# A change to a kernel

A Trainium2 kernel in raw Bass. Each change is traced through the code before it is run; then its result is given, and at the end why.

## The inputs

From the reference program:

~~~python
D_MODEL = 1024
BATCH = 1
SEQ = 256
DEPTH = 1
D_MIX = D_MODEL
ATT_WIDTH = D_MIX // 2
POOL_WIDTH = D_MIX - ATT_WIDTH
HEAD_DIM = 64
N_HEADS = ATT_WIDTH // HEAD_DIM
IDX_HEADS = 4
IDX_DIM = 64
IDX_ROPE_DIM = 32
INDEX_TOPK = 256
POOL_WINDOWS = (2, 4, 8, 16)
N_POOL_GROUPS = len(POOL_WINDOWS)
POOL_CH = POOL_WIDTH // N_POOL_GROUPS
D_FF = 2816
ROPE_THETA = 10000.0
NORM_EPS = 1e-6
Q_BLOCK = 128
IN_SPLITS = (ATT_WIDTH, ATT_WIDTH, ATT_WIDTH, IDX_HEADS * IDX_DIM, IDX_DIM, IDX_HEADS, POOL_WIDTH)
IN_COLS = sum(IN_SPLITS)
CHUNK = 128
A_WIDTH = D_MODEL
A_HEADS = 8
A_HEAD_DIM = A_WIDTH // A_HEADS
B_WIDTH = D_MODEL
B_GROUPS = 16
B_GROUP_DIM = B_WIDTH // B_GROUPS
CONV_WIDTH = 3
D_FF_2 = ((8 * D_MODEL // 3 + 127) // 128) * 128
N_IN = 2 * A_WIDTH + 3 * B_WIDTH + 2 * D_MODEL
EPS = 1e-6
_drawn_inputs = setup_inputs
def setup_inputs(seed=0):
    out = dict(first_inputs(seed))
    for name, value in second_inputs(seed + 1).items():
        if name != "x":
            out[name + "_2"] = value
    return out
def setup_inputs(seed=0):
    import zlib
    import numpy as np
    out = dict(_drawn_inputs(seed))
    spreads = {}
    factors = {'ffn1_norm': 2.995,
     'q_norm': 8.0,
     'k_norm': 8.0,
     'ffn2_norm': 6.077,
     'sgu_norm_2': 36.528,
     'sgu_b_2': 33.128,
     'ffn2_norm_2': 29.32,
     'pool_scale': 3.932,
     'ffn1_norm_2': 8.0,
     'mix_norm_2': 4.77}
    for name, (base, spread) in spreads.items():
        noise = np.random.default_rng([zlib.crc32(name.encode()), seed]).standard_normal(out[name].shape)
        drawn = base * np.exp(spread * noise) if base else spread * noise
        out[name] = __import__('jax').numpy.asarray(drawn.astype(out[name].dtype))
    for name, factor in factors.items():
        out[name] = (out[name] * factor).astype(out[name].dtype)
    return out
~~~

## The kernel

This version passes the check below. Parts that the changes do not touch are left out, as marked.

~~~python
from contextlib import ExitStack
import numpy as np
import concourse.bass as bass
from concourse import mybir
F32 = mybir.dt.float32
F32R = mybir.dt.float32r
BF16 = mybir.dt.bfloat16
ALU = mybir.AluOpType
ACT = mybir.ActivationFunctionType
AX = mybir.AxisListType
P = 128
D = 1024
S = 256
KC = D // P
TT = S // P
FF = 2816
FC = FF // P
HEADS, HD = 8, 64
ATT = HEADS * HD
PAIRS = ATT // P
IH, ID, IROT = 4, 64, 32
TOPK = 64
POOLS = (2, 4, 8, 16)
THETA = 10000.0
EPS = 1e-6
SGU_HEADS = 8
CONV = 3
BW = 1024
HALF = BW // 2
RING = 4
IDX_W = IH * ID + ID + IH
IDX_K = BW // IDX_W
IDX_B = -(-KC // IDX_K)
TOK_K = BW // 512
TOK_B = KC // TOK_K
FFN_B = 3 * FC
UP_B = 2 * FC
LEAD = 6
LOOPED = FC - LEAD
MIX1_B = 4 * TOK_B + IDX_B + KC
CONV_B, GATE_B = 3 * KC, 4 * KC
MIX2_B = 2 * TOK_B + CONV_B + KC + GATE_B + KC
START = np.cumsum([0, FFN_B, MIX1_B, FFN_B, FFN_B, MIX2_B, FFN_B]).tolist()
BLOCKS = START[-1]
X_NEW = np.cumsum([0, KC, 4, KC, KC, 4, KC]).tolist()
COLS = {"ffn1": 0, "mix": 8, "ffn2": 16, "ffn1_2": 24, "mix_2": 32, "ffn2_2": 40, "final": 48, "sgu": 56,
        "conv": 64, "pool": 88}
NCOLS = 92
PHASE_GAIN = ["ffn1", "mix", "ffn2", "ffn1_2", "mix_2", "ffn2_2", "final"]
C_COS, C_SIN, C_ICOS, C_ISIN, C_ID, C_BAND = 0, 128, 256, 288, 320, 448
NCONST = 448 + 2 * 4 * 256
UNSEL, NEG, MASKED = -3.0e38, -2.0e38, -1.0e30
def build(nc, stream, x_in, cols_in, rows_in, const_in, sgu_w_in, pool_w_in, out):
    ctx = ExitStack()
    with ctx:
        def sb(name, shape, dt=F32):
            return ctx.enter_context(nc.sbuf_tensor(name, shape, dt))
        def sem(name):
            return ctx.enter_context(nc.semaphore(name))
        w_raw = sb("w_raw", [P, RING, BW])
        w_hi = sb("w_hi", [P, RING, BW], F32R)
        w_lo = sb("w_lo", [P, RING, BW], F32R)
# ... lines 63 to 134 left out
        pair = [ctx.enter_context(nc.psum_tensor(f"pair{i}", [P, 2, 512], F32)) for i in range(4)]
        bank = [pair[i // 2][:, i % 2, :] for i in range(8)]
        ident = const[:, C_ID:C_ID + P]
        def acc(m):
            return bank[m // 2][:, (m % 2) * S:(m % 2 + 1) * S]
        arrived = [sem(f"arrived{i}") for i in range(RING)]
        half_arrived = [sem(f"half_arrived{i}") for i in range(2)]
        half_hi_done = sem("half_hi_done")
        half_split = sem("half_split")
        w_hi_done = sem("w_hi_done")
        w_split = sem("w_split")
        w_used = sem("w_used")
        x_loaded = [sem(f"x_loaded{c}") for c in range(4)]
        cols_loaded = sem("cols_loaded")
        const_loaded = sem("const_loaded")
        rows_loaded = sem("rows_loaded")
        sgu_loaded = sem("sgu_loaded")
        pool_loaded = sem("pool_loaded")
        spare_set = sem("spare_set")
# ... lines 154 to 249 left out
        diagonal_done = sem("diagonal_done")
        spread_done = sem("spread_done")
        stored = sem("stored")
        block = ctx.enter_context(nc.Block())
        @block.sync
        def _(sp):
            for n in range(2):
                sp.dma_start(w_raw[:, n, 0:HALF], stream[n, :, 0:HALF]).then_inc(half_arrived[n], 16)
            for n in range(2):
                sp.dma_start(w_raw[:, n, HALF:BW], stream[n, :, HALF:BW]).then_inc(arrived[n], 16)
            for c in range(2, 4):
                sp.dma_start(x[:, 2 * c:2 * c + 2, :], x_in[:, 2 * c:2 * c + 2, :]).then_inc(x_loaded[c], 16)
            for n in range(2, RING):
                sp.dma_start(w_raw[:, n, :], stream[n]).then_inc(arrived[n], 16)
            with sp.Fori(1, BLOCKS // RING) as i:
                for j in range(RING):
                    sp.wait_ge(w_split, RING * i + (j - RING + 1))
                    sp.dma_start(w_raw[:, j, :],
                                 stream[bass.ds(RING * i + j, 1), :, :].rearrange("a p c -> p (a c)")
                                 ).then_inc(arrived[j], 16)
            for n in range(BLOCKS // RING * RING, BLOCKS):
                sp.wait_ge(w_split, n - RING + 1)
                sp.dma_start(w_raw[:, n % RING, :], stream[n]).then_inc(arrived[n % RING], 16)
            for c in range(4):
                sp.wait_ge(out_ready, c + 1)
                sp.dma_start(out[:, 2 * c:2 * c + 2, :], x_sq[:, 2 * c:2 * c + 2, :]).then_inc(stored, 16)
            sp.wait_ge(stored, 64)
        @block.gpsimd
        def _(pool):
# ... lines 279 to 281 left out
            def add_squares(p):
                for k in range(1, KC):
                    pool.wait_ge(x_sq_done, KC * p + k + 1)
                    if k > 1:
                        pool.wait_ge(x_sq_added, (KC - 1) * p + k - 1)
                    nc.gpsimd.tensor_tensor(x_sq[:, 0, :], x_sq[:, 0, :], x_sq[:, k, :], ALU.add).then_inc(x_sq_added, 1)
            def hidden_lo(e):
                for f in range(FC):
                    pool.wait_ge(hid_hi_done, FC * e + f + 1)
                    nc.gpsimd.tensor_tensor(hid_lo[:, f, :], hid_b[:, f % 2, :], hid_hi[:, f, :].bitcast(F32),
                                            ALU.subtract).then_inc(hid_split, 1)
            add_squares(0)
            pool.dma_start(const[:], const_in).then_inc(const_loaded, 16)
# ... lines 295 to 315 left out
            def terms_together(a):
                pool.wait_ge(qk_sin, 4 * (a + 1))
                pool.wait_ge(qk_cos, 2 * (a + 1))
                for t in range(TT):
                    nc.gpsimd.tensor_tensor(qk_b[:, 2 * a + t, :], qk_b[:, 2 * a + t, :], qk_a[:, 2 * a + t, :],
                                            ALU.add).then_inc(qk_roped, 1)
# ... lines 322 to 328 left out
            def conv_lo(m):
                pool.wait_ge(yb_hi_done, m + 1)
                nc.gpsimd.tensor_tensor(yb_lo[:, m, :], conv_y, yb_hi[:, m, :].bitcast(F32), ALU.subtract).then_inc(yb_split, 1)
            def scale_gate_b(m):
                pool.wait_ge(gb_added, m + 1)
                nc.gpsimd.tensor_tensor(gb_s, gb_s, rstd[:], ALU.mult).then_inc(gb_scaled, 1)
# ... lines 335 to 347 left out
            for m in range(KC):
                pool.wait_ge(mix_hi_done, 4 + HEADS + m + 1)
                nc.gpsimd.tensor_tensor(mix_lo[:, m, :], merged, mix_hi[:, m, :].bitcast(F32), ALU.subtract).then_inc(mix_split, 1)
            add_squares(5)
            hidden_lo(3)
        @block.scalar
        def _(act):
            def split(n, i=0, per=0):
                if n >= BLOCKS:
                    return
                slot = n % RING
                act.wait_ge(arrived[slot], 16 * (n // RING + 1) + 16 * (per // RING) * i)
                if n >= RING:
                    act.wait_ge(w_used, n - RING + 1 + per * i)
                nc.scalar.activation(w_hi[:, slot, :], w_raw[:, slot, :], ACT.Copy).then_inc(w_hi_done, 1)
            def square(p, k):
                nc.scalar.activation(x_sq[:, k, :], x[:, k, :], ACT.Square).then_inc(x_sq_done, 1)
            def input_hi(p, k):
                g = COLS[PHASE_GAIN[p]] + k
                nc.scalar.activation(x_hi[:, k, :], x[:, k, :], ACT.Identity, scale=cols[:, g:g + 1]).then_inc(x_hi_done, 1)
            def gained(k):
                g = COLS["final"] + k
                nc.scalar.activation(x[:, k, :], x[:, k, :], ACT.Identity, scale=cols[:, g:g + 1]).then_inc(x_gained, 1)
            def first_input():
                for c in range(4):
                    act.wait_ge(x_loaded[c], 16)
                    input_hi(0, 2 * c)
                    input_hi(0, 2 * c + 1)
                    if c == 1:
                        for n in range(2):
                            act.wait_ge(arrived[n], 16)
                            nc.scalar.activation(w_hi[:, n, HALF:BW], w_raw[:, n, HALF:BW], ACT.Copy).then_inc(w_hi_done, 1)
                    if 1 <= c < 3:
                        square(0, 2 * c - 2)
                        square(0, 2 * c - 1)
                split(2)
                for k in range(4, KC):
                    square(0, k)
            def paired_input(p):
                for c in range(4):
                    act.wait_ge(x_new, X_NEW[p - 1] + c + 1)
                    input_hi(p, 2 * c)
                    input_hi(p, 2 * c + 1)
                    if 1 <= c < 3:
                        square(p, 2 * c - 2)
                        square(p, 2 * c - 1)
                split(START[p] + 2)
                for k in range(4, KC):
                    square(p, k)
            def rms_root(p):
                act.wait_ge(ms_done, p + 1)
                nc.scalar.activation(root[:], ms[:], ACT.Sqrt).then_inc(root_done, 1)
            def ffn(e, n0, p):
                for b in range(3, 8):
                    split(n0 + b)
                rms_root(p)
                def fetch(f, j, i=0):
                    act.wait_ge(w_used, n0 + 2 * f + 2 + 8 * i)
                    nc.scalar.activation(low_s[:], pair[j][:, :, S:2 * S], ACT.Copy).then_inc(low_copied, 1)
                def gate(f):
                    act.wait_ge(gate_scaled, FC * e + 1 + f)
                    nc.scalar.activation(silu, gate_s, ACT.Silu).then_inc(silu_done, 1)
                def hidden(f, i=0):
                    act.wait_ge(hid_done, FC * e + 1 + f + 4 * i)
                    nc.scalar.activation(hid_hi[:, bass.ds(4 * i + f, 1), :], hid_b[:, f % 2, :].unsqueeze(1),
                                         ACT.Copy).then_inc(hid_hi_done, 1)
                def step(f, i=0):
                    fetch(f - 2, f % 4, i)
                    hidden(f - 3, i)
                    split(n0 + 2 * f + 2, i, 8)
                    gate(4 * i + (f - 2))
                    split(n0 + 2 * f + 3, i, 8)
                fetch(0, 2)
                split(n0 + 8)
                gate(0)
                fetch(1, 3)
                hidden(0)
                split(n0 + 9)
                gate(1)
                for f in range(4, LEAD):
                    step(f)
                with act.Fori(0, LOOPED // 4) as i:
                    for j in range(4):
                        step(LEAD + j, i)
                fetch(FC - 2, FC % 4)
                hidden(FC - 3)
                split(n0 + UP_B + 2)
                gate(FC - 2)
                fetch(FC - 1, (FC + 1) % 4)
                hidden(FC - 2)
                gate(FC - 1)
                split(n0 + UP_B + 3)
                hidden(FC - 1)
                def output(m):
                    act.wait_ge(x_new, X_NEW[p] + m + 1)
                    if p < 5:
                        input_hi(p + 1, m)
                    square(p + 1, m)
                    if p == 5:
                        act.wait_ge(x_sq_done, KC * 6 + m + 1)
                        gained(m)
                if p == 5:
                    act.wait_ge(spare_set, 1)
                    nc.scalar.activation(spare[:], zeros[:, 0:1], ACT.Sqrt).then_inc(spare_set, 1)
                for b in range(1, FC):
                    split(n0 + UP_B + b + 3)
                    for m in range(KC - 1):
                        if DOWN_LAST[m] == b - 1:
                            output(m)
                output(KC - 1)
            def attention_mixer(n0, p):
# ... lines 459 to 463 left out
                def tokens_out(dst, src, used, done):
                    act.wait_ge(w_used, n0 + used)
                    for t in range(TT):
                        nc.scalar.activation(dst[t], src[t], ACT.Identity, scale=r_col[:, t:t + 1]).then_inc(done, 1)
                def token_squares(a):
                    act.wait_ge(qk_cos, 2 * a + 2)
                    act.wait_ge(qk_sin, 4 * a + 4)
                    for t in range(TT):
                        nc.scalar.activation(q_tok[:, 2 * a + t, :], bank[4 + 2 * a + t][:, :], ACT.Square,
                                             scale=r_col[:, t:t + 1]).then_inc(qk_sq, 1)
# ... lines 474 to 492 left out
                act.wait_ge(idx_T, 1)
                nc.scalar.activation(qiT[:].rearrange("p c s -> p (c s)"), bank[6][:, :], ACT.Copy).then_inc(idx_T_copied, 1)
                nc.scalar.activation(kiT[:], bank[7][:, 0:S], ACT.Copy).then_inc(idx_T_copied, 1)
                split(n0 + 16)
                split(n0 + 17)
# ... lines 498 to 507 left out
                for g in range(4):
                    act.wait_ge(pool_mean, g // 2 + 1)
                    nc.scalar.activation(pool_in[:, g, :], bank[2 + g // 2][:, (g % 2) * S:(g % 2 + 1) * S],
                                         ACT.Copy).then_inc(pool_mean_copied, 1)
                split(n0 + 20)
                for g in range(4):
# ... lines 514 to 521 left out
                for b in range(4):
                    act.wait_ge(qk_T, b + 1)
                    nc.scalar.activation((qT, kT)[b // 2][:, 2 * (b % 2):2 * (b % 2) + 2, :],
                                         bank[(6, 7, 4, 5)[b]][:].rearrange("p (c s) -> p c s", c=2),
                                         ACT.Copy).then_inc(qk_T_copied, 1)
                for s in range(1, HEADS + 4):
                    if s >= 4:
# ... lines 529 to 531 left out
                        nc.scalar.activation(mix_hi[lo:lo + HD, hd // 2, :], bank[7][lo:lo + HD, 0:S],
                                             ACT.Copy).then_inc(mix_hi_done, 1)
                    if 3 <= s <= HEADS + 2:
                        hd = s - 3
# ... lines 536 to 538 left out
                        nc.scalar.activation(probT[:, hd % 2, :], bank[6][:, 0:3 * P],
                                             ACT.Copy).then_inc(probT_copied, 1)
                    if s <= HEADS:
                        hd = s - 1
# ... lines 543 to 552 left out
            def gated_mixer(n0, p):
# ... lines 554 to 570 left out
                def high_gate_b(m):
                    act.wait_ge(w_used, n0 + 8 + 3 * m + 3)
                    nc.scalar.activation(gb_low, bank[4 * (m % 2) + 2][:, S:2 * S], ACT.Copy).then_inc(gb_copied, 1)
                def first_tap(m):
                    act.wait_ge(conv_read, m + 1)
                    nc.scalar.activation(conv_a, conv_in[:, 0:S], ACT.Identity,
                                         scale=cols[:, COLS["conv"] + m:COLS["conv"] + m + 1]).then_inc(tap_done, 1)
                def conv_hi(m):
                    act.wait_ge(conv_done, m + 1)
                    nc.scalar.activation(yb_hi[:, m, :], conv_y, ACT.Copy).then_inc(yb_hi_done, 1)
                for m in range(KC):
                    b = n0 + 8 + 3 * m
# ... lines 583 to 587 left out
                    act.wait_ge(w_used, b + 2)
                    nc.scalar.activation(low_s[:], pair[2 * (m % 2)][:, :, S:2 * S], ACT.Copy).then_inc(cx_copied, 1)
                    if m:
                        conv_hi(m - 1)
# ... lines 592 to 600 left out
                def u_act(m):
                    act.wait_ge(u_scaled, m + 1)
                    nc.scalar.activation(u_s[:, m, :], u_s[:, m, :], ACT.Gelu_apprx_tanh).then_inc(u_gelu, 1)
                def ya_part(m):
                    act.wait_ge(ya_done, m + 1)
                    nc.scalar.activation(ya_hi[:, m, :], u_s[:, m, :], ACT.Copy).then_inc(ya_hi_done, 1)
                for m in range(3):
                    u_act(m)
# ... lines 609 to 626 left out
                for m in range(KC):
# ... lines 628 to 630 left out
                    act.wait_ge(w_used, b + 2)
                    nc.scalar.activation(low_s[:], pair[j][:, :, S:2 * S], ACT.Copy).then_inc(gates_copied, 1)
                    split(b + 5)
                    act.wait_ge(gates_scaled, m + 1)
                    nc.scalar.activation(sig, gates, ACT.Sigmoid).then_inc(sig_done, 1)
                    split(b + 6)
                    act.wait_ge(w_used, b + 4)
                    nc.scalar.activation(hid_b[:], pair[j + 1][:, :, S:2 * S], ACT.Copy).then_inc(y_copied, 1)
                    split(b + 7)
                    act.wait_ge(merged_done, m + 1)
                    nc.scalar.activation(mix_hi[:, m, :], merged, ACT.Copy).then_inc(mix_hi_done, 1)
                for b in range(76, 82):
                    split(n0 + b)
            act.dma_start(x[:, 0:2, :], x_in[:, 0:2, :]).then_inc(x_loaded[0], 16)
            act.dma_start(cols[:], cols_in).then_inc(cols_loaded, 16)
            act.dma_start(x[:, 2:4, :], x_in[:, 2:4, :]).then_inc(x_loaded[1], 16)
            act.wait_ge(filled, 1)
            nc.scalar.activation(spare[:], zeros[:, 0:1], ACT.Copy).then_inc(spare_set, 1)
            for n in range(2):
                act.wait_ge(half_arrived[n], 16)
                nc.scalar.activation(w_hi[:, n, 0:HALF], w_raw[:, n, 0:HALF], ACT.Copy).then_inc(half_hi_done, 1)
            act.wait_ge(cols_loaded, 16)
            first_input()
            ffn(0, START[0], 0)
            attention_mixer(START[1], 1)
            paired_input(2)
            ffn(1, START[2], 2)
            ffn(2, START[3], 3)
# ... lines 659 to 664 left out
        def _(dve):
            steps = [0]
            def step(ins):
                steps[0] += 1
                ins.then_inc(dve_step, 1)
                dve.wait_ge(dve_step, steps[0])
            def split(n, i=0, per=0):
                if n >= BLOCKS:
                    return
                slot = n % RING
                dve.wait_ge(w_hi_done, n + 1 + per * i)
                nc.vector.tensor_tensor(w_lo[:, slot, :], w_raw[:, slot, :], w_hi[:, slot, :].bitcast(F32),
                                        ALU.subtract).then_inc(w_split, 1)
            def input_lo(p, k):
                g = COLS[PHASE_GAIN[p]]
                dve.wait_ge(x_hi_done, 8 * p + k + 1)
                nc.vector.scalar_tensor_tensor(x_lo[:, k, :], x[:, k, :], cols[:, g + k:g + k + 1],
                                               x_hi[:, k, :].bitcast(F32), ALU.mult, ALU.subtract).then_inc(x_split, 1)
            def residual(p):
                for c in range(4):
                    if c < 3:
                        dve.wait_ge(acc_done, 3 * (p // 3) + c + 1)
                    else:
                        dve.wait_ge(w_used, START[p + 1])
                    two = x[:, 2 * c:2 * c + 2, :].rearrange("p a s -> p (a s)")
                    nc.vector.tensor_tensor(two, bank[c][:, :], two, ALU.add).then_inc(x_new, 1)
                    if c:
                        input_lo(p + 1, 2 * c - 2)
                        input_lo(p + 1, 2 * c - 1)
                input_lo(p + 1, KC - 2)
                input_lo(p + 1, KC - 1)
                split(START[p + 1] + 2)
            def inv_root(ms_ap, root_ap, nt, r):
                step(nc.vector.reciprocal(r, root_ap))
                step(nc.vector.scalar_tensor_tensor(nt, ms_ap, -0.5, r, ALU.mult, ALU.mult))
                step(nc.vector.tensor_tensor(nt, nt, r, ALU.mult))
                return nc.vector.scalar_tensor_tensor(r, nt, 1.5, r, ALU.add, ALU.mult)
            def mean_square(p):
                dve.wait_ge(sumsq_done, p + 1)
                nc.vector.tensor_scalar(ms[:], bank[STAT[p]][:, 0:S], 1.0 / D, EPS, ALU.mult, ALU.add).then_inc(ms_done, 1)
            def inverse_root(p):
                dve.wait_ge(root_done, p + 1)
                inv_root(ms[:], root[:], newton[:], rstd[:]).then_inc(rstd_done, 1)
                dve.wait_ge(rstd_done, p + 1)
            def rms(p):
                mean_square(p)
                inverse_root(p)
            def token_scales(n):
                dve.wait_ge(rT_done, n)
                for t in range(TT):
                    last = nc.vector.tensor_copy(r_col[:, t:t + 1], bank[2][:, t * P:t * P + 1])
                    step(last)
                nc.vector.tensor_scalar(r_col16[:], r_col[:], IH ** -0.5 * ID ** -0.5, None,
                                        ALU.mult).then_inc(r_col_done, 1)
            def ffn(e, n0, p):
                for b in range(3, 7):
                    split(n0 + b)
                mean_square(p)
                split(n0 + 7)
                inverse_root(p)
                def add(f, j, reused=True):
                    if reused:
                        dve.wait_ge(hid_done, FC * e + f)
                    dve.wait_ge(low_copied, FC * e + 1 + f)
                    nc.vector.tensor_tensor(sum_s, pair[j][:, :, 0:S], low_s[:], ALU.add).then_inc(parts_added, 1)
                    dve.wait_ge(parts_added, FC * e + 1 + f)
                    nc.vector.tensor_tensor(gate_s, gate_s, rstd[:], ALU.mult).then_inc(gate_scaled, 1)
                def product(f, slot, reused=True):
                    dve.wait_ge(silu_done, FC * e + 1 + f)
                    if reused:
                        dve.wait_ge(hid_split, FC * e + f - 1)
                    nc.vector.tensor_tensor(hid_b[:, slot, :], silu, up_s, ALU.mult).then_inc(hid_done, 1)
                def step(f, i=0):
                    add(4 * i + (f - 2), f % 4)
                    split(n0 + 2 * f + 2, i, 8)
                    product(4 * i + (f - 2), f % 2)
                    split(n0 + 2 * f + 3, i, 8)
                add(0, 2, e > 0)
                split(n0 + 8)
                product(0, 0, e > 0)
                add(1, 3)
                split(n0 + 9)
                product(1, 1, e > 0)
                for f in range(4, LEAD):
                    step(f)
                with dve.Fori(0, LOOPED // 4) as i:
                    for j in range(4):
                        step(LEAD + j, i)
# ... lines 753 to 758 left out
                def output(m):
                    if DOWN_ENDS[m]:
                        dve.wait_ge(w_used, n0 + UP_B + DOWN_LAST[m] + 1)
                    else:
                        dve.wait_ge(down_done, (KC - 2) * e + m + 1 - sum(DOWN_ENDS[:m]))
                    y_s = y_b[:, m % 2, :]
                    nc.vector.tensor_reduce(y_s, bank[m % 4].rearrange("p (a s) -> p s a", a=2), AX.X,
                                            ALU.add).then_inc(down_read, 1)
                    dve.wait_ge(down_read, KC * e + m + 1)
                    nc.vector.scalar_tensor_tensor(y_s, y_s, 0.5, rstd[:], ALU.mult, ALU.mult).then_inc(y_scaled, 1)
                    dve.wait_ge(y_scaled, KC * e + m + 1)
                    nc.vector.tensor_tensor(x[:, m, :], x[:, m, :], y_s, ALU.add).then_inc(x_new, 1)
# ... lines 771 to 780 left out
            def attention_mixer(n0, p):
# ... lines 782 to 786 left out
                def heads_of(tile):
                    return tile.rearrange("p (h d) -> p h d", d=HD)
                def rotation_terms(a):
                    dve.wait_ge(w_used, n0 + 4 * a + 4)
                    h = HD // 2
                    for t in range(TT):
                        src, dst = heads_of(bank[4 + 2 * a + t]), heads_of(qk_b[:, 2 * a + t, :])
                        nc.vector.tensor_tensor(heads_of(qk_a[:, 2 * a + t, :]), src,
                                                rope_c[:, a, t, :].unsqueeze(1).to_broadcast([P, HEADS, HD]),
                                                ALU.mult).then_inc(qk_cos, 1)
                        for lo, hi in ((0, h), (h, 0)):
                            nc.vector.tensor_tensor(dst[:, :, lo:lo + h], src[:, :, hi:hi + h],
                                                    rope_s[:, a, t, lo:lo + h].unsqueeze(1).to_broadcast([P, HEADS, h]),
                                                    ALU.mult).then_inc(qk_sin, 1)
                def token_square_sums(a):
                    dve.wait_ge(qk_sq, 2 * a + 2)
                    step(nc.vector.tensor_reduce(qk_ss[:, 16 * a:16 * a + 16],
                                                 q_tok[:, 2 * a:2 * a + 2, :].rearrange("p t (h d) -> p (t h) d", d=HD),
                                                 AX.X, ALU.add))
# ... lines 806 to 828 left out
                step(nc.vector.tensor_tensor(t4, x1, sin, ALU.mult))
                nc.vector.tensor_tensor(x1, t1, t2, ALU.subtract).then_inc(idx_roped, 1)
                nc.vector.tensor_tensor(x2, t3, t4, ALU.add).then_inc(idx_roped, 1)
                split(n0 + 13)
# ... lines 833 to 848 left out
                for hd in range(IH):
                    for t in range(TT):
# ... lines 851 to 855 left out
                        else:
                            dve.wait_ge(score_sum, TT * hd + t - 1)
                            last = nc.vector.scalar_tensor_tensor(dst, rel[t][:, hd, :], w, dst, ALU.mult, ALU.add)
                        last.then_inc(score_done if hd == IH - 1 else score_sum, 1)
                split(n0 + 17)
                def top_round(r):
                    for t in range(TT):
                        if r:
                            dve.wait_ge(top_taken, TT * (r - 1) + t + 1)
                        else:
                            dve.wait_ge(score_done, t + 1)
                        nc.vector.max(top8[:, t, :], score[:, t, 0:(t + 1) * P]).then_inc(top_found, 1)
                    for t in range(TT):
                        dve.wait_ge(top_found, TT * r + t + 1)
                        nc.vector.match_replace(score[:, t, 0:(t + 1) * P], top8[:, t, :], score[:, t, 0:(t + 1) * P],
                                                UNSEL).then_inc(top_taken, 1)
# ... lines 872 to 877 left out
                for g in range(4):
                    dve.wait_ge(mix_hi_done, 2 * (g // 2) + 2)
                    nc.vector.scalar_tensor_tensor(mix_lo[:, PAIRS + g, :],
                                                   bank[2 + g // 2][:, (g % 2) * S:(g % 2 + 1) * S],
                                                   cols[:, COLS["pool"] + g:COLS["pool"] + g + 1],
                                                   mix_hi[:, PAIRS + g, :].bitcast(F32), ALU.mult,
                                                   ALU.subtract).then_inc(mix_split, 1)
                top_round(4)
                top_round(5)
# ... lines 887 to 901 left out
                for s in range(1, HEADS + 4):
# ... lines 903 to 911 left out
                    if s >= 4:
# ... lines 913 to 915 left out
                        nc.vector.tensor_tensor(mix_lo[lo:lo + HD, hd // 2, :], bank[7][lo:lo + HD, 0:S],
                                                mix_hi[lo:lo + HD, hd // 2, :].bitcast(F32),
                                                ALU.subtract).then_inc(mix_split, 1)
                    if 2 <= s <= HEADS + 1:
                        hd = s - 2
# ... lines 921 to 929 left out
            def gated_mixer(n0, p):
# ... lines 931 to 940 left out
                def tap(m, k):
                    g = COLS["conv"] + k * KC + m
                    return cols[:, g:g + 1]
                def conv_input(m):
                    dve.wait_ge(gc_scaled, m + 1)
                    nc.vector.tensor_tensor(conv_in[:, 1:S + 1], xb_s, gc_s, ALU.mult).then_inc(conv_read, 1)
                def other_taps(m):
                    dve.wait_ge(tap_done, m + 1)
                    for k in (1, 2):
                        if k == 2:
                            dve.wait_ge(conv_mid, 2 * m + 1)
                        nc.vector.scalar_tensor_tensor(conv_a, conv_in[:, k:S + k], tap(m, k), conv_a, ALU.mult,
                                                       ALU.add).then_inc(conv_mid, 1)
                def add_gate_b(m):
                    dve.wait_ge(gb_copied, m + 1)
                    nc.vector.tensor_tensor(gb_s, bank[4 * (m % 2) + 2][:, 0:S], gb_low, ALU.add).then_inc(gb_added, 1)
                def conv_output(m):
                    dve.wait_ge(gb_scaled, m + 1)
                    dve.wait_ge(conv_mid, 2 * m + 2)
                    if m:
                        dve.wait_ge(yb_split, m)
                    nc.vector.tensor_tensor(conv_y, conv_a, gb_s, ALU.mult).then_inc(conv_done, 1)
# ... lines 963 to 993 left out
                def u_scale(m):
                    dve.wait_ge(w_used, n0 + 32 + m + 1)
                    nc.vector.tensor_tensor(u_s[:, m, :], bank[4 + (m + 3) % 4][:, 0:S], rstd[:], ALU.mult).then_inc(u_scaled, 1)
                def ya_part(m):
                    dve.wait_ge(ya_hi_done, m + 1)
                    nc.vector.tensor_tensor(ya_lo[:, m, :], u_s[:, m, :], ya_hi[:, m, :].bitcast(F32),
                                            ALU.subtract).then_inc(ya_split, 1)
                u_scale(0)
                split(n0 + 36)
# ... lines 1003 to 1053 left out
                        dve.wait_ge(mix_split, 4 + HEADS + m)
                    nc.vector.tensor_tensor(merged, branch[:, 0:S], branch[:, S:2 * S], ALU.add).then_inc(merged_done, 1)
                    split(b + 7)
                for b in range(76, 82):
                    split(n0 + b)
                residual(p)
            for n in range(2):
                dve.wait_ge(half_hi_done, n + 1)
                nc.vector.tensor_tensor(w_lo[:, n, 0:HALF], w_raw[:, n, 0:HALF], w_hi[:, n, 0:HALF].bitcast(F32),
                                        ALU.subtract).then_inc(half_split, 1)
            for k in range(4):
                input_lo(0, k)
            for n in range(2):
                dve.wait_ge(w_hi_done, n + 1)
                nc.vector.tensor_tensor(w_lo[:, n, HALF:BW], w_raw[:, n, HALF:BW], w_hi[:, n, HALF:BW].bitcast(F32),
                                        ALU.subtract).then_inc(w_split, 1)
            for k in range(4, KC):
                input_lo(0, k)
            split(2)
            ffn(0, START[0], 0)
# ... lines 1074 to 1092 left out
        def _(pe):
            def three(dst, a_hi, a_lo, b_hi, b_lo, first, last):
                nc.tensor.matmul(dst, a_hi, b_hi, start=first, stop=False, skip_group_check=True)
                nc.tensor.matmul(dst, a_hi, b_lo, start=False, stop=False, skip_group_check=True)
                return nc.tensor.matmul(dst, a_lo, b_hi, start=False, stop=last, skip_group_check=True)
            def both(dst, a_hi, a_lo, b_hl, first, last):
                nc.tensor.matmul(dst, a_hi, b_hl.rearrange("p a s -> p (a s)"), start=first, stop=False, skip_group_check=True)
                return nc.tensor.matmul(dst[:, 0:S], a_lo, b_hl[:, 0, :], start=False, stop=last, skip_group_check=True)
            def wide_block(n, dst, b_hl, i=0, per=0):
                slot = n % RING
                pe.wait_ge(w_split, n + 1 + per * i)
                for k in range(KC):
                    w = slice(k * P, (k + 1) * P)
                    last = both(dst[:], w_hi[:, slot, w], w_lo[:, slot, w], b_hl[:, k, :, :], k == 0, k == KC - 1)
                last.then_inc(w_used, 1)
            def feature_block(n, dst, b_hi, b_lo, i=0, per=0, p=None, ready=None):
                slot = n % RING
                pe.wait_ge(w_split, n + 1 + per * i)
                for k in range(KC):
                    if p is not None:
                        pe.wait_ge(x_split, 8 * p + k + 1)
                    if ready is not None:
                        pe.wait_ge(ready, k + 1)
                    w = slice(k * P, (k + 1) * P)
                    last = three(dst, w_hi[:, slot, w], w_lo[:, slot, w], b_hi[:, k, :], b_lo[:, k, :], k == 0, k == KC - 1)
                last.then_inc(w_used, 1)
            def token_block(n, b, per_block, width, dst, p=None):
                slot = n % RING
                pe.wait_ge(w_split, n + 1)
                for kk in range(min(per_block, KC - b * per_block)):
                    k = b * per_block + kk
                    if p is not None:
                        pe.wait_ge(x_split, 8 * p + k + 1)
                    for t in range(TT):
                        tok, w = slice(t * P, (t + 1) * P), slice(kk * width, (kk + 1) * width)
                        last = three(dst[t][:, 0:width], x_hi[:, k, tok], x_lo[:, k, tok], w_hi[:, slot, w],
                                     w_lo[:, slot, w], k == 0, k == KC - 1)
                last.then_inc(w_used, 1)
            def chunk_block(n, b_hi, b_lo, i=0, per=0, first=False, part=range(KC)):
                slot = n % RING
                pe.wait_ge(w_split, n + 1 + per * i)
                for m in part:
                    w = slice(m * P, (m + 1) * P)
                    last = three(acc(m), w_hi[:, slot, w], w_lo[:, slot, w], b_hi, b_lo, first and m % 2 == 0, False)
                    if m == KC - 1:
                        last.then_inc(w_used, 1)
            def last_chunk(n, b_hi, b_lo):
                slot = n % RING
                pe.wait_ge(w_split, n + 1)
                for m in range(KC):
                    w = slice(m * P, (m + 1) * P)
                    last = three(acc(m), w_hi[:, slot, w], w_lo[:, slot, w], b_hi, b_lo, False, True)
                    if m % 2 and m < KC - 1:
                        last.then_inc(acc_done, 1)
                last.then_inc(w_used, 1)
            def sum_squares(p):
                pe.wait_ge(x_sq_added, (KC - 1) * (p + 1))
                nc.tensor.matmul(bank[STAT[p]][:, 0:S], ones[:], x_sq[:, 0, :], start=True, stop=True,
                                 skip_group_check=True).then_inc(sumsq_done, 1)
            def token_scales(p):
                pe.wait_ge(rstd_done, p + 1)
                for t in range(TT):
                    last = nc.tensor.transpose(bank[2][:, t * P:(t + 1) * P], rstd[:, t * P:(t + 1) * P], ident)
                last.then_inc(rT_done, 1)
            def ffn(e, n0, p):
                if p == 0:
                    pe.wait_ge(half_split, 2)
                for k in range(KC):
                    if k == (KC // 2 if p == 0 else 0):
                        pe.wait_ge(w_split, n0 + 2)
                    pe.wait_ge(x_split, 8 * p + k + 1)
                    w = slice(k * P, (k + 1) * P)
                    for c in range(2):
                        slot = (n0 + c) % RING
                        last = both(bank[4 + c][:, :], w_hi[:, slot, w], w_lo[:, slot, w], x_hl[:, k, :, :], k == 0, k == KC - 1)
                        if k == KC - 1:
                            last.then_inc(w_used, 1)
                wide_block(n0 + 2, bank[6], x_hl)
                wide_block(n0 + 3, bank[7], x_hl)
                sum_squares(p)
                def chunk(f, j, i=0):
                    wide_block(n0 + 2 * f, bank[2 * j], x_hl, i, 8)
                    wide_block(n0 + 2 * f + 1, bank[2 * j + 1], x_hl, i, 8)
                for f in range(2, LEAD):
                    if f == 3:
                        pe.wait_ge(ms_done, p + 1)
                    elif f >= 4:
                        pe.wait_ge(parts_added, FC * e + f - 3)
                    chunk(f, (f + 2) % 4)
                with pe.Fori(0, LOOPED // 4) as i:
                    for j in range(4):
                        pe.wait_ge(parts_added, 4 * i + (FC * e + LEAD + j - 3))
                        chunk(LEAD + j, j, i)
                for m in range(KC):
                    if m == 0:
                        pe.wait_ge(parts_added, FC * e + FC - 3)
                    elif m == 2:
                        pe.wait_ge(parts_added, FC * e + FC - 2)
                    elif m >= 4:
                        pe.wait_ge(down_read, KC * e + m - 3)
                    for k in range(FC):
                        tile = FC * m + k
                        n, w = n0 + UP_B + tile // KC, slice(tile % KC * P, (tile % KC + 1) * P)
                        if tile % KC == 0:
                            pe.wait_ge(w_split, n + 1)
                        if m == 0:
                            pe.wait_ge(hid_split, FC * e + k + 1)
                        last = both(bank[m % 4][:, :], w_hi[:, n % RING, w], w_lo[:, n % RING, w], hid_hl[:, k, :, :], k == 0,
                                    k == FC - 1)
                        if tile % KC == KC - 1:
                            last.then_inc(w_used, 1)
                        elif k == FC - 1:
                            last.then_inc(down_done, 1)
            def attention_mixer(n0, p):
# ... lines 1207 to 1258 left out
                pe.wait_ge(rel_done, 4)
                def pooled(g, part=range(KC)):
                    chunk_block(n0 + 19 + g, mix_hi[:, PAIRS + g, :], mix_lo[:, PAIRS + g, :], first=(g == 0), part=part)
                pooled(0)
# ... lines 1263 to 1378 left out
            for k in range(KC):
                pe.wait_ge(x_sq_done, KC * 6 + k + 1)
                for t in range(TT):
                    last = nc.tensor.matmul(bank[4][:, t:t + 1], x_sq[:, k, t * P:(t + 1) * P], ones[:, 0:1],
                                            start=(k == 0 and t == 0), stop=(k == KC - 1), skip_group_check=True)
            last.then_inc(sumsq_done, 1)
            for t in range(TT):
                pe.wait_ge(diagonal_done, t + 1)
                last = nc.tensor.matmul(bank[5][:, t * P:(t + 1) * P], ones[:], newton[:, t * P:(t + 1) * P],
                                        start=True, stop=True, skip_group_check=True)
            last.then_inc(spread_done, 1)
MIX1_SPLITS = (1, 2, 4, 7, 9)
DOWN_LAST = [((m + 1) * FC - 1) // KC for m in range(KC)]
DOWN_ENDS = [((m + 1) * FC) % KC == 0 for m in range(KC)]
STAT = [3, 3, 3, 3, 3, 3, 4]
WARM = 16
def _cols(a):
    return np.asarray(a, np.float32).reshape(-1, P).T
def _features(w):
    return w.reshape(KC, P, -1, P).transpose(2, 1, 0, 3).reshape(-1, P, BW)
def _tokens(w, per_block):
    width = w.shape[1]
    n = -(-KC // per_block)
    out = np.zeros((n, P, BW), np.float32)
    for k in range(KC):
        b, j = divmod(k, per_block)
        out[b, :, j * width:(j + 1) * width] = w[k * P:(k + 1) * P]
    return out
def _chunks(w):
    return w.reshape(-1, P, BW)
def _ffn(gate, up, down):
    g, u = _features(gate), _features(up)
    d = down.reshape(FC, P, KC, P).transpose(2, 0, 1, 3).reshape(FC, KC, P, P).transpose(0, 2, 1, 3).reshape(FC, P, BW)
    return np.concatenate([np.stack([w[f] for f in range(FC) for w in (g, u)]), d])
# ... lines 1413 to 1415 left out
    def tables(half):
        inv = np.float32(THETA) ** (-np.arange(half, dtype=np.float32) / np.float32(half))
        ang = pos[:, None] * inv[None, :]
        return np.cos(ang), np.sin(ang)
# ... lines 1420 to 1434 left out
def kernel(**inputs):
# ... lines 1436 to 1445 left out
    stream = np.concatenate([
        _ffn(w1["ffn1_w_gate"], w1["ffn1_w_up"], w1["ffn1_w_down"]),
        _tokens(wi[:, 0:ATT], TOK_K), _tokens(wi[:, ATT:2 * ATT], TOK_K), _tokens(wi[:, 3 * ATT:n_idx], IDX_K),
        _tokens(wi[:, n_idx:], TOK_K), _tokens(wi[:, 2 * ATT:3 * ATT], TOK_K), wo[4:], wo[:4],
        _ffn(w1["ffn2_w_gate"], w1["ffn2_w_up"], w1["ffn2_w_down"]),
        _ffn(up1[:, :FF], up1[:, FF:], w1["ffn1_w_out_2"]),
# ... lines 1452 to 1472 left out
    args = [nc.dram_tensor(k, v.shape, F32, kind="ExternalInput").ap() for k, v in arrays.items()]
    args.append(nc.dram_tensor("out", (P, KC, S), F32, kind="ExternalOutput").ap())
# ... lines 1475 to 1479 left out
~~~

## The check

Each version is built for the chip and then run in the instruction-level simulator with its race detector on. The run must end, and the outputs must be finite and agree with the reference within bounds. A version can fail by a data race, a semaphore race, a deadlock, NaN or inf, wrong values, a read of memory that it has not written, or a refusal by the build. The simulator fills memory that was never written with NaN and refuses most reads of bytes that still belong to an earlier tile.

## Change 1, to the kernel above

~~~diff
--- before.py
+++ after.py
@@ -26,7 +26,7 @@
 SGU_HEADS = 8
 CONV = 3
 BW = 1024
-HALF = BW // 2
+HALF, QUARTER = BW // 2, BW // 4
 RING = 4
 IDX_W = IH * ID + ID + IH
 IDX_K = BW // IDX_W
@@ -138,13 +138,14 @@
         def acc(m):
             return bank[m // 2][:, (m % 2) * S:(m % 2 + 1) * S]
         arrived = [sem(f"arrived{i}") for i in range(RING)]
-        half_arrived = [sem(f"half_arrived{i}") for i in range(2)]
-        half_hi_done = sem("half_hi_done")
-        half_split = sem("half_split")
+        quarter_arrived = [sem(f"quarter_arrived{i}") for i in range(4)]
+        quarter_hi_done = sem("quarter_hi_done")
+        quarter_split = sem("quarter_split")
         w_hi_done = sem("w_hi_done")
         w_split = sem("w_split")
         w_used = sem("w_used")
-        x_loaded = [sem(f"x_loaded{c}") for c in range(4)]
+        x_first = [sem(f"x_first{k}") for k in range(2)]
+        x_loaded = [sem(f"x_loaded{c}") for c in range(1, 4)]
         cols_loaded = sem("cols_loaded")
         const_loaded = sem("const_loaded")
         rows_loaded = sem("rows_loaded")
@@ -253,12 +254,13 @@
         block = ctx.enter_context(nc.Block())
         @block.sync
         def _(sp):
-            for n in range(2):
-                sp.dma_start(w_raw[:, n, 0:HALF], stream[n, :, 0:HALF]).then_inc(half_arrived[n], 16)
+            for q in range(2):
+                for n in range(2):
+                    part = slice(q * QUARTER, (q + 1) * QUARTER)
+                    sp.dma_start(w_raw[:, n, part], stream[n, :, part]).then_inc(quarter_arrived[2 * q + n], 16)
             for n in range(2):
                 sp.dma_start(w_raw[:, n, HALF:BW], stream[n, :, HALF:BW]).then_inc(arrived[n], 16)
-            for c in range(2, 4):
-                sp.dma_start(x[:, 2 * c:2 * c + 2, :], x_in[:, 2 * c:2 * c + 2, :]).then_inc(x_loaded[c], 16)
+            sp.dma_start(x[:, 6:8, :], x_in[:, 6:8, :]).then_inc(x_loaded[2], 16)
             for n in range(2, RING):
                 sp.dma_start(w_raw[:, n, :], stream[n]).then_inc(arrived[n], 16)
             with sp.Fori(1, BLOCKS // RING) as i:
@@ -368,19 +370,32 @@
             def gained(k):
                 g = COLS["final"] + k
                 nc.scalar.activation(x[:, k, :], x[:, k, :], ACT.Identity, scale=cols[:, g:g + 1]).then_inc(x_gained, 1)
+            def first_quarter(q):
+                for n in range(2):
+                    part = slice(q * QUARTER, (q + 1) * QUARTER)
+                    act.wait_ge(quarter_arrived[2 * q + n], 16)
+                    nc.scalar.activation(w_hi[:, n, part], w_raw[:, n, part], ACT.Copy).then_inc(quarter_hi_done, 1)
             def first_input():
-                for c in range(4):
-                    act.wait_ge(x_loaded[c], 16)
-                    input_hi(0, 2 * c)
-                    input_hi(0, 2 * c + 1)
-                    if c == 1:
-                        for n in range(2):
-                            act.wait_ge(arrived[n], 16)
-                            nc.scalar.activation(w_hi[:, n, HALF:BW], w_raw[:, n, HALF:BW], ACT.Copy).then_inc(w_hi_done, 1)
-                    if 1 <= c < 3:
-                        square(0, 2 * c - 2)
-                        square(0, 2 * c - 1)
+                first_quarter(0)
+                act.wait_ge(cols_loaded, 16)
+                for k in range(2):
+                    act.wait_ge(x_first[k], 16)
+                    input_hi(0, k)
+                first_quarter(1)
+                act.wait_ge(x_loaded[0], 16)
+                for k in range(2, 4):
+                    input_hi(0, k)
+                for n in range(2):
+                    act.wait_ge(arrived[n], 16)
+                    nc.scalar.activation(w_hi[:, n, HALF:BW], w_raw[:, n, HALF:BW], ACT.Copy).then_inc(w_hi_done, 1)
+                for c in range(2, 4):
+                    act.wait_ge(x_loaded[c - 1], 16)
+                    for k in range(2 * c, 2 * c + 2):
+                        input_hi(0, k)
                 split(2)
+                for k in range(4):
+                    square(0, k)
+                split(3)
                 for k in range(4, KC):
                     square(0, k)
             def paired_input(p):
@@ -398,7 +413,7 @@
                 act.wait_ge(ms_done, p + 1)
                 nc.scalar.activation(root[:], ms[:], ACT.Sqrt).then_inc(root_done, 1)
             def ffn(e, n0, p):
-                for b in range(3, 8):
+                for b in range(3 if p else 4, 8 if p else 10):
                     split(n0 + b)
                 rms_root(p)
                 def fetch(f, j, i=0):
@@ -418,11 +433,13 @@
                     gate(4 * i + (f - 2))
                     split(n0 + 2 * f + 3, i, 8)
                 fetch(0, 2)
-                split(n0 + 8)
+                if p:
+                    split(n0 + 8)
                 gate(0)
                 fetch(1, 3)
                 hidden(0)
-                split(n0 + 9)
+                if p:
+                    split(n0 + 9)
                 gate(1)
                 for f in range(4, LEAD):
                     step(f)
@@ -641,15 +658,13 @@
                     nc.scalar.activation(mix_hi[:, m, :], merged, ACT.Copy).then_inc(mix_hi_done, 1)
                 for b in range(76, 82):
                     split(n0 + b)
-            act.dma_start(x[:, 0:2, :], x_in[:, 0:2, :]).then_inc(x_loaded[0], 16)
+            act.dma_start(x[:, 0, :], x_in[:, 0, :]).then_inc(x_first[0], 16)
             act.dma_start(cols[:], cols_in).then_inc(cols_loaded, 16)
-            act.dma_start(x[:, 2:4, :], x_in[:, 2:4, :]).then_inc(x_loaded[1], 16)
+            act.dma_start(x[:, 1, :], x_in[:, 1, :]).then_inc(x_first[1], 16)
+            act.dma_start(x[:, 2:4, :], x_in[:, 2:4, :]).then_inc(x_loaded[0], 16)
+            act.dma_start(x[:, 4:6, :], x_in[:, 4:6, :]).then_inc(x_loaded[1], 16)
             act.wait_ge(filled, 1)
             nc.scalar.activation(spare[:], zeros[:, 0:1], ACT.Copy).then_inc(spare_set, 1)
-            for n in range(2):
-                act.wait_ge(half_arrived[n], 16)
-                nc.scalar.activation(w_hi[:, n, 0:HALF], w_raw[:, n, 0:HALF], ACT.Copy).then_inc(half_hi_done, 1)
-            act.wait_ge(cols_loaded, 16)
             first_input()
             ffn(0, START[0], 0)
             attention_mixer(START[1], 1)
@@ -717,10 +732,10 @@
                 nc.vector.tensor_scalar(r_col16[:], r_col[:], IH ** -0.5 * ID ** -0.5, None,
                                         ALU.mult).then_inc(r_col_done, 1)
             def ffn(e, n0, p):
-                for b in range(3, 7):
+                for b in range(3, 7 if p else 9):
                     split(n0 + b)
                 mean_square(p)
-                split(n0 + 7)
+                split(n0 + (7 if p else 9))
                 inverse_root(p)
                 def add(f, j, reused=True):
                     if reused:
@@ -740,10 +755,12 @@
                     product(4 * i + (f - 2), f % 2)
                     split(n0 + 2 * f + 3, i, 8)
                 add(0, 2, e > 0)
-                split(n0 + 8)
+                if p:
+                    split(n0 + 8)
                 product(0, 0, e > 0)
                 add(1, 3)
-                split(n0 + 9)
+                if p:
+                    split(n0 + 9)
                 product(1, 1, e > 0)
                 for f in range(4, LEAD):
                     step(f)
@@ -1057,12 +1074,14 @@
                 for b in range(76, 82):
                     split(n0 + b)
                 residual(p)
-            for n in range(2):
-                dve.wait_ge(half_hi_done, n + 1)
-                nc.vector.tensor_tensor(w_lo[:, n, 0:HALF], w_raw[:, n, 0:HALF], w_hi[:, n, 0:HALF].bitcast(F32),
-                                        ALU.subtract).then_inc(half_split, 1)
-            for k in range(4):
-                input_lo(0, k)
+            for q in range(2):
+                for n in range(2):
+                    part = slice(q * QUARTER, (q + 1) * QUARTER)
+                    dve.wait_ge(quarter_hi_done, 2 * q + n + 1)
+                    nc.vector.tensor_tensor(w_lo[:, n, part], w_raw[:, n, part], w_hi[:, n, part].bitcast(F32),
+                                            ALU.subtract).then_inc(quarter_split, 1)
+                for k in range(2 * q, 2 * q + 2):
+                    input_lo(0, k)
             for n in range(2):
                 dve.wait_ge(w_hi_done, n + 1)
                 nc.vector.tensor_tensor(w_lo[:, n, HALF:BW], w_raw[:, n, HALF:BW], w_hi[:, n, HALF:BW].bitcast(F32),
@@ -1155,9 +1174,9 @@
                     last = nc.tensor.transpose(bank[2][:, t * P:(t + 1) * P], rstd[:, t * P:(t + 1) * P], ident)
                 last.then_inc(rT_done, 1)
             def ffn(e, n0, p):
-                if p == 0:
-                    pe.wait_ge(half_split, 2)
                 for k in range(KC):
+                    if p == 0 and k in (0, 2):
+                        pe.wait_ge(quarter_split, k + 2)
                     if k == (KC // 2 if p == 0 else 0):
                         pe.wait_ge(w_split, n0 + 2)
                     pe.wait_ge(x_split, 8 * p + k + 1)
@@ -1169,7 +1188,8 @@
                             last.then_inc(w_used, 1)
                 wide_block(n0 + 2, bank[6], x_hl)
                 wide_block(n0 + 3, bank[7], x_hl)
-                sum_squares(p)
+                if p:
+                    sum_squares(p)
                 def chunk(f, j, i=0):
                     wide_block(n0 + 2 * f, bank[2 * j], x_hl, i, 8)
                     wide_block(n0 + 2 * f + 1, bank[2 * j + 1], x_hl, i, 8)
@@ -1179,6 +1199,8 @@
                     elif f >= 4:
                         pe.wait_ge(parts_added, FC * e + f - 3)
                     chunk(f, (f + 2) % 4)
+                    if p == 0 and f == 2:
+                        sum_squares(p)
                 with pe.Fori(0, LOOPED // 4) as i:
                     for j in range(4):
                         pe.wait_ge(parts_added, 4 * i + (FC * e + LEAD + j - 3))
@@ -1391,7 +1413,7 @@
 DOWN_LAST = [((m + 1) * FC - 1) // KC for m in range(KC)]
 DOWN_ENDS = [((m + 1) * FC) % KC == 0 for m in range(KC)]
 STAT = [3, 3, 3, 3, 3, 3, 4]
-WARM = 16
+WARM = 12
 def _cols(a):
     return np.asarray(a, np.float32).reshape(-1, P).T
 def _features(w):
~~~

### Trace

1. The hunks, in order.
 - QUARTER = 256 is added.
 - `half_*` semaphores become `quarter_arrived` (4), `quarter_hi_done` and `quarter_split`. `x_loaded` shrinks to 3, and `x_first` (2) is new.
 - SP loads four quarters of `w_raw` slots 0 and 1, then the upper halves, then x chunks 6:8.
 - ACT: `first_quarter` is new and `first_input` is reordered. In phase 0 blocks 4 to 9 are split before `rms_root`. For p = 0 `split(n0 + 8)` and `split(n0 + 9)` leave their old places.
 - ACT issues x 0, cols, x 1, x 2:4 and x 4:6.
 - DVE: phase 0 splits 3 to 8, `mean_square`, split 9, `inverse_root`; the quarter subtractions alternate with `input_lo`.
 - PE: quarter waits at k = 0 and k = 2, and `sum_squares(0)` moves behind chunk 2.
 - WARM goes from 16 to 12.

2. Are all columns of slots 0 and 1 loaded once? q = 0 gives 0:256 and q = 1 gives 256:512, on `quarter_arrived[2q + n]`, indices 0, 1, 2, 3. The upper half 512:1024 stays on `arrived[n]`. Each quarter semaphore has one DMA and is waited at 16, the full count that the Trainium skill's DMA page demands. `arrived[0]` still gets 16 once before block 4, and `split(4)` waits 32. Every column is covered.

3. Are all x chunks loaded under the name that is waited on? k = 0 and 1 use `x_first[0]` and `x_first[1]`; 2:4 uses `x_loaded[0]`; 4:6 uses `x_loaded[1]`; 6:8 uses `x_loaded[2]`. In `first_input`, `act.wait_ge(x_loaded[0], 16)` guards k = 2, 3. At c = 2 the wait is on `x_loaded[1]` for k = 4, 5, and at c = 3 on `x_loaded[2]` for k = 6, 7. Gains are read only after `act.wait_ge(cols_loaded, 16)`, which precedes `input_hi(0, 0)`. The squares come after all these waits, so no x element is read early.

4. ACT and DVE counts at the start. ACT increments `quarter_hi_done` to 1, 2, then `x_hi_done` to 1, 2, then `quarter_hi_done` to 3, 4, then `x_hi_done` to 3, 4. Next come `w_hi_done` 1, 2, `x_hi_done` 5 to 8, and `split(2)` makes `w_hi_done` 3. DVE waits `2 * q + n + 1` = 1, 2, then `x_hi_done` 1, 2, then 3, 4 and 3, 4, then `w_hi_done` 1, 2, then `x_hi_done` 5 to 8, then `w_hi_done` 3. The two orders match, and ACT waits for nothing from DVE here.

5. Does PE read only finished columns? Step k uses columns 128k to 128k+127. k = 0, 1 lie in quarter 0 of both slots, and `pe.wait_ge(quarter_split, k + 2)` gives 2, after both n. k = 2, 3 lie in quarter 1, with a wait of 4. k = 4 waits `w_split` 2 and covers 512 upward. The `w_hi` quarters are ordered through DVE, which waited on ACT's increment before its own. x operands wait `x_split` k + 1, and DVE increments it in k order. The thresholds fit.

6. Can SP overwrite slot 0 of `w_raw` while a quarter is being read? Block 4 is loaded after `w_split` reaches 1. That increment is DVE's upper-half subtraction, behind the four quarter subtractions on a strict FIFO engine. ACT's reads finished first: the quarters through `quarter_hi_done`, the half through `w_hi_done`. Slot 1 does the same with `w_split` 2. No reader is left.

7. Does splitting blocks 8 and 9 before `rms_root` form a cycle? ACT `split(n)` waits `w_used` n - 3: split 4 wants 1, split 8 wants 5, split 9 wants 6.
 - PE without the statistic: blocks 0, 1 give `w_used` 2, blocks 2, 3 give 4, and chunk(2), blocks 4 and 5, gives 6. The wait at f == 3 on `ms_done` comes after these.
 - Blocks 4 and 5 need `w_split` 5 and 6. DVE's `range(3, 9)` delivers them before `mean_square`, needing `w_hi_done` 5 and 6, which ask only for `w_used` 1 and 2.
 - DVE split 8 needs `w_hi_done` 9, hence `w_used` 5, which is block 4.
 With `sum_squares` in its new place none of these waits depends on the statistic.

8. The statistic chain. `sum_squares(0)` waits `x_sq_added` 7. GpSimd needs `x_sq_done` 2 to 8, and ACT issues squares 0 to 3, `split(3)`, squares 4 to 7. `split(3)` waits only `arrived[3]` 16, an unconditional SP load. Then `sumsq_done` 1, DVE `mean_square`, `ms_done` 1, and PE proceeds to f = 3. DVE's split 9 wants `w_hi_done` 10, which ACT issues before `rms_root`. `rms_root` then gives `root_done` 1, for which `inverse_root` waits after split 9. No engine waits on its own later work.

9. The loads behind split 9: `arrived[1]` must be 48, from blocks 1, 5 and 9. SP's load of 9 waits `w_split` 6, and block 8 before it waits 5. Both come from DVE's loop before `mean_square`.

10. PSUM. chunk(2) uses j = (2+2)%4 = 0, banks 0 and 1. STAT[0] is bank 3. chunk(3) has j = 1, banks 2 and 3, and follows the `ms_done` 1 wait, so DVE's read of bank 3 has finished. Does chunk(4), j = 2, banks 4 and 5, collide with ACT's `fetch(0, 2)`? It waits `parts_added` 1, which DVE reaches after `low_copied` 1, so both reads are over. chunk(5), banks 6 and 7, waits 2. `sum_squares` has start=True in bank 3, where no other group is open.

11. Slot reuse and block totals. ACT's split 8 overwrites `w_hi` slot 0 after `w_used` 5, block 4 finished; split 9 overwrites slot 1 after 6. DVE's `w_lo` writes follow through `w_hi_done`. ACT order for p = 0 is 2, 3, 4 to 9, and `step(4)` continues with 10. DVE has 2, 3 to 8, 9, then 10. For p > 0 the conditionals restore ACT 3 to 7, 8, 9 and DVE 3 to 6, 7, 8, 9. No block is skipped or doubled, so the constant offsets in the loops stay right.

12. Later use of x and `x_sq`. DVE's writes to x come after `mean_square`, which follows GpSimd's last addition and hence ACT's squares. The next `square(1, m)` waits on `x_new`, again behind PE's read of `x_sq[:, 0, :]`. The delayed squares therefore race with nothing.

13. WARM's use is in left-out lines; the printed part only shows a smaller count. Three net semaphores are added against the 256 on the core, of which some are reserved, though the total cannot be formed from the printed code. No SBUF is added. The new operands are narrower slices of the same engine operations.

14. Weighing. The riskiest change is moving splits 8 and 9 ahead of the root, which would deadlock had the statistic still blocked chunk 2. It is closed by `if p == 0 and f == 2: sum_squares(p)` coming after `chunk(f, (f + 2) % 4)`, with DVE's `range(3, 7 if p else 9)`. The arithmetic is unchanged. The forecast is a pass, with slight doubt left for the unseen warm-up lines.

Verdict before the run: it passes the check (chance of passing: 93 in 100).

### Result

The version passed the check. It also gave the right result on a Trainium2 chip.

## Why change 1 passed

A near version failed with a semaphore race:

~~~text
SemaphoreRace: Activation (I-551) waits for semaphore $104 quarter_arrived0 >= 16, which can be met by SP (I-52) (incremented it to 16) and also by SP (I-54) (incremented it to 32): on hardware the wait may pass after either.
~~~

From that version to this one:

~~~diff
--- before.py
+++ after.py
@@ -139,5 +139,5 @@
             return bank[m // 2][:, (m % 2) * S:(m % 2 + 1) * S]
         arrived = [sem(f"arrived{i}") for i in range(RING)]
-        quarter_arrived = [sem(f"quarter_arrived{i}") for i in range(2)]
+        quarter_arrived = [sem(f"quarter_arrived{i}") for i in range(4)]
         quarter_hi_done = sem("quarter_hi_done")
         quarter_split = sem("quarter_split")
@@ -258,5 +258,5 @@
                 for n in range(2):
                     part = slice(q * QUARTER, (q + 1) * QUARTER)
-                    sp.dma_start(w_raw[:, n, part], stream[n, :, part]).then_inc(quarter_arrived[n], 16)
+                    sp.dma_start(w_raw[:, n, part], stream[n, :, part]).then_inc(quarter_arrived[2 * q + n], 16)
             for n in range(2):
                 sp.dma_start(w_raw[:, n, HALF:BW], stream[n, :, HALF:BW]).then_inc(arrived[n], 16)
@@ -374,5 +374,5 @@
                 for n in range(2):
                     part = slice(q * QUARTER, (q + 1) * QUARTER)
-                    act.wait_ge(quarter_arrived[n], 16 * (q + 1))
+                    act.wait_ge(quarter_arrived[2 * q + n], 16)
                     nc.scalar.activation(w_hi[:, n, part], w_raw[:, n, part], ACT.Copy).then_inc(quarter_hi_done, 1)
             def first_input():
~~~

The easiest place to break was the count on which ACT waits for a quarter. SP issues four quarter loads with nothing between them. The near version put both quarters of a slot on `quarter_arrived[n]`, and the message names the result. ACT's wait for `quarter_arrived0 >= 16` could be met by I-52 or by I-54, by position likely the q = 0 and q = 1 loads of slot 0. The DMA page gives the mechanism: engines finish independently, so increments of the second load can fill the count before the first has landed. ACT could then copy stale columns 0:256.

Here `.then_inc(quarter_arrived[2 * q + n], 16)` gives indices 0, 1, 2, 3, and `act.wait_ge(quarter_arrived[2 * q + n], 16)` is the full count of the only DMA on each. The same holds for `x_first[0]`, `x_first[1]` and the three `x_loaded` semaphores.

The early splits of blocks 8 and 9 hold too. They want `w_used` 5 and 6, which chunk 2 supplies. PE waits for `ms_done` only at `if f == 3:`, and DVE's `range(3, 7 if p else 9)` puts blocks 4 and 5 before `mean_square`.

The trace in hindsight. The forecast was right, and step 2 decided it by finding one DMA per quarter semaphore and a wait at the full 16. Step 14 is false: splits 8 and 9 "would deadlock had the statistic still blocked chunk 2", closed by the moved `sum_squares(p)`. In its old place `sum_squares(0)` needs only `x_sq_added` 7. ACT issues all eight squares before `split(4)`, so PE would go on to chunk 2; the move breaks no cycle (that order not run). The closing lines are the `ms_done` wait at f == 3 and DVE's range. Step 13 left WARM's use to left-out lines; the pass settles that doubt.

To carry over. When a change cuts a load into pieces waited for separately, check that every piece in flight has its own semaphore and is waited at that DMA's full count of 16.
